# A change to a kernel

A Trainium2 kernel in raw Bass. Each change is traced through the code before it is run; then its result is given, and at the end why.

## The inputs

From the reference program:

~~~python
D_MODEL = 1024
BATCH = 1
SEQ = 512
DEPTH = 2
MEM_LEN = 256
EPS = 1e-6
NEG_INF = -1e30
FORCE_SCORE = 1e4
POOL_WIDTH = D_MODEL // 2
POOL_WINDOWS = (2, 4, 8, 16)
POOL_GROUPS = len(POOL_WINDOWS)
POOL_GROUP_DIM = POOL_WIDTH // POOL_GROUPS
DN_WIDTH = D_MODEL - POOL_WIDTH
DN_HEAD_DIM = 128
DN_HEADS = DN_WIDTH // DN_HEAD_DIM
DN_CONV = 4
DN_CHUNK = 64
A_SIZES = (POOL_WIDTH, DN_WIDTH, DN_WIDTH, DN_WIDTH, DN_WIDTH, DN_HEADS, DN_HEADS)
IN_A_COLS = POOL_WIDTH + 4 * DN_WIDTH + 2 * DN_HEADS
NSA_HEAD_DIM = 64
NSA_HEADS = D_MODEL // NSA_HEAD_DIM
NSA_GROUPS = 4
NSA_REP = NSA_HEADS // NSA_GROUPS
NSA_KV = NSA_GROUPS * NSA_HEAD_DIM
CMP_LEN = 32
CMP_STRIDE = 16
CMP_HIDDEN = 2 * NSA_HEAD_DIM
SLC_LEN = 64
SLC_TOP = 16
WINDOW = 512
NSA_QBLOCK = 32
C_SIZES = (D_MODEL, NSA_KV, NSA_KV, NSA_KV, NSA_KV, NSA_KV, NSA_KV, 3 * NSA_HEADS)
IN_C_COLS = D_MODEL + 6 * NSA_KV + 3 * NSA_HEADS
XA_HEADS = 4
XA_HEAD_DIM = D_MODEL // XA_HEADS
FF_DIM = 4 * D_MODEL
def setup_inputs(seed=0):
    out = dict(first_inputs(seed))
    for name, value in second_inputs(seed + 1).items():
        if name != "x":
            out[name + "_2"] = value
    return out
def setup_inputs(seed=0):
    import zlib
    import numpy as np
    out = dict(_drawn_inputs(seed))
    spreads = {}
    factors = {'c_pe_k': 8.0,
     'xa_ln': 8.0,
     'xa_mem_ln': 4.777,
     'a_q_gain_2': 8.0,
     'a_k_gain_2': 8.0,
     'a_sinks_2': 8.0,
     'b_conv_b_2': 8.0,
     'c_gamma_2': 8.0}
    for name, (base, spread) in spreads.items():
        noise = np.random.default_rng([zlib.crc32(name.encode()), seed]).standard_normal(out[name].shape)
        drawn = base * np.exp(spread * noise) if base else spread * noise
        out[name] = jnp.asarray(drawn.astype(out[name].dtype))
    for name, factor in factors.items():
        out[name] = (out[name] * factor).astype(out[name].dtype)
    return out
~~~

## The kernel

This version passes the check below. Parts that the changes do not touch are left out, as marked.

~~~python
from contextlib import ExitStack
import concourse.bass as bass
from concourse import mybir
F32 = mybir.dt.float32
U32 = mybir.dt.uint32
ALU = mybir.AluOpType
ACT = mybir.ActivationFunctionType
AX = mybir.AxisListType
P = 128
D = 1024
KB = D // P
T1 = 512
META = 16
T2 = T1 + META
# ... lines 15 to 18 left out
NT2 = (T2 + P - 1) // P
# ... lines 20 to 41 left out
LEVELS = [1, 2, 4, 8, 16, 32, 64]
# ... lines 43 to 47 left out
CONST_AT = {}
# ... lines 49 to 58 left out
PARAM_AT = {}
# ... lines 60 to 64 left out
NARROW = {"beta": (0, 4), "alpha": (4, 4), "nsa_gate": (8, 48), "ig": (56, 8), "fg": (64, 8)}
N_NARROW = 72
# ... lines 67 to 71 left out
    before = list(NORM.values())[-1]["group0"] if NORM else 0
# ... lines 73 to 84 left out
_norm("final", 8, 1)
_norm("A0", 8, 1)
_norm("A0_qk", 1, 10)
_norm("B", 8, 1)
_norm("B_h", 2, 8)
_norm("C", 8, 1)
_norm("C_o", 1, 8)
# ... lines 92 to 102 stand in the diff
def normed(name):
    return NORM[name]["group0"] + NORM[name]["groups"]
def rooted(name):
    return NORM[name]["index"] + 1
def spread_before(name):
    return sum(N["groups"] for N in NORM.values() if N["groups"] > 1 and N["index"] < NORM[name]["index"])
# ... lines 109 to 113 left out
def build(nc, x_in, mem_in, meta_in, w_tiles, w_narrow, w_cmp, consts, pick_halves, params, out, stop=None):
    ctx = ExitStack()
    with ctx:
# ... lines 117 to 123 left out
        Z = sb("Z", [P, 32 * T2])
        AUX = sb("AUX", [P, 20 * T2])
# ... lines 126 to 128 left out
        nar = sb("nar", [P, KB, N_NARROW])
# ... lines 130 to 132 left out
        def K(name, a=0, b=None):
            at, w = CONST_AT[name]
            return cst[:, at + a:at + (w if b is None else b)]
        def K2(name, width):
            at = CONST_AT[name][0]
            return cst[:, at:at + width]
        def Q(name, a=0, b=None):
            at, w = PARAM_AT[name]
            return par[:, at + a:at + (w if b is None else b)]
        def blocks(buf, T, at=0, n=None):
# ... lines 143 to 145 left out
        X1, X2 = blocks(xn, T1, 0, 8), blocks(xn, T2, 0, 8)
        A1, A2 = blocks(AUX, T1, 0, 20), blocks(AUX, T2, 0, 20)
# ... lines 148 to 156 left out
        lin_done = sem("lin_done")
# ... lines 158 to 163 left out
        norm_rows = sem("norm_rows")
        xn_whole = sem("xn_whole")
        norm_bc = sem("norm_bc")
        norm_done = sem("norm_done")
        dve_step = sem("dve_step")
        act_step = sem("act_step")
        t_ps = sem("t_ps")
        t_sb = sem("t_sb")
        mile = sem("mile")
# ... lines 173 to 193 left out
        hg_diff, hg_exp, hg_mul, hg_ps, hg_att, hg_end, hg_endexp, hg_k, hg_act = (
            sem(n) for n in ("hg_diff", "hg_exp", "hg_mul", "hg_ps", "hg_att", "hg_end", "hg_endexp", "hg_k", "hg_act"))
        hg_kt, hg_ktsb, hg_o, hg_osb, hg_ds, hg_st = (
            sem(n) for n in ("hg_kt", "hg_ktsb", "hg_o", "hg_osb", "hg_ds", "hg_st"))
        IO_LOADS = 5
        per = {"delta": 24, "mem0": 4, "nsa": 22, "mem1": 4, "win0": 9, "mlstm": 25, "hgrn": 10}
        STEPS_BY = {n: sum(list(per.values())[:i + 1]) for i, n in enumerate(per)}
        SLOPE = [2.0 ** (-8.0 * (h + 1) / 16) for h in range(16)]
        N_S, N_BANK = 4, 3
# ... lines 203 to 221 left out
        gate_rows = AUX[:, 9528:10040]
# ... lines 223 to 225 left out
        def nsa_jobs():
            jobs = []
# ... lines 228 to 255 left out
        def memory_jobs():
            jobs = []
            for h in range(4):
                for i in range(4):
                    q = slice(P * i, P * i + P)
                    jobs.append(dict(nq=P, nk=MEM, scale=1.0 / 16, group=h * 4 + i, first=True, last=True, gate=None,
                                     slope=None, tab=None, sink=None,
                                     scores=[(Z1[:, 2 * h + e, q], xk[:, 2 * h + e, :]) for e in range(2)],
# ... lines 264 to 268 left out
        def window_jobs(layer):
            jobs = []
# ... lines 271 to 292 left out
        for name, jobs in STAGES:
# ... lines 294 to 338 left out
        ML_USES = ["row", "row", "piece"]
# ... lines 340 to 343 left out
        def ml_bank(n, kind="row"):
            at = [i for i, k in enumerate(ML_USES) if k == kind][n - 1]
            return PX[:, at % 2, :]
        def last_of_half(j, c):
            return j == max(J for J, C, _a, _e in ML_PIECES if C == c)
        AC = AUX[:, 0:8 * T2].rearrange("p (h t) -> p h t", h=8)
# ... lines 350 to 352 left out
        kD = [Z[:, hz + T2 * (2 + j):hz + T2 * (3 + j)] for j in range(2)]
        EQ = [Z[:, hz + T2 * (4 + j):hz + T2 * (5 + j)] for j in range(4)]
        h0 = hz + 8 * T2
# ... lines 356 to 361 stand in the diff
            return [(0, 0, T)] if T <= 512 else [(0, 0, T // 2), (1, T // 2, T)]
        def norm_spec(name):
            L = lambda n, i, w=8: [Q(n, w * i + b, w * i + b + 1) for b in range(w)]
            r1b, r2b = [res1[:, b, :] for b in range(8)], [resid[:, b, :] for b in range(8)]
            x1b, x2b = [X1[:, b, :] for b in range(8)], [X2[:, b, :] for b in range(8)]
            if name == "a":
                return r1b, x1b, L("a_ln", 0), 1.0 / D, T1
            if name == "c":
                return r1b, x1b, L("c_ln", 0), 1.0 / D, T1
            if name[:2] in ("xa", "ff"):
                return r1b, x1b if name[:2] == "xa" else [A1[:, 8 + b, :] for b in range(8)], L(name[:2] + "_ln", int(name[2])), 1.0 / D, T1
            if name[:3] == "mem":
                return ([memx[:, b, :] for b in range(8)], [memn[:, b, :] for b in range(8)],
                        L("xa_mem_ln", int(name[3])), 1.0 / D, MEM)
            if name == "final":
                return r1b, r1b, L("final_ln", 0), 1.0 / D, T1
            if name in ("A0", "B", "C", "A1"):
                return r2b, x2b, L("norm_gain", ("A0", "B", "C", "A1").index(name)), 1.0 / D, T2
            if name == "dn_qk":
                bl = [A1[:, b, :] for b in range(8)]
                return bl, bl, [float(P) ** -0.5] * 4 + [1.0] * 4, 1.0, T1
            if name == "dn_o":
                bl = [A1[:, 4 + b, :] for b in range(4)]
                return bl, bl, [Q("o_norm")] * 4, 1.0 / P, T1
            if name in ("A0_qk", "A1_qk"):
                i = int(name[1])
                bl = [Z2[:, b, :] for b in range(10)]
                return bl, bl, [Q("q_gain", i, i + 1)] * 8 + [Q("k_gain", i, i + 1)] * 2, 1.0 / 64, T2
            if name == "B_h":
                bl = [Z2[:, 16 + b, :] for b in range(16)]
                return bl, bl, L("b_h_gain", 0, 16), 1.0 / 256, T2
            if name == "C_o":
                bl = [Z2[:, b, :] for b in range(8)]
                return bl, bl, L("c_o_gain", 0), 1.0 / P, T2
# ... lines 396 to 419 left out
        def lin_src(name):
            T = LIN[name]["T"]
# ... lines 422 to 441 left out
        last_tile = LIN[LAST_LIN[LAYERS[-1]]]["tile0"] + LIN[LAST_LIN[LAYERS[-1]]]["tiles"]
# ... lines 443 to 447 left out
        def factors(name):
            T = norm_spec(name)[-1]
            return std_buf[:, NORM[name]["index"] % 2, 0:T]
        block = ctx.enter_context(nc.Block())
        @block.sync
        def _(sp):
# ... lines 454 to 467 left out
        def _(pe):
            nt = [0]
            def t_step():
                n = nt[0]
                nt[0] += 1
                if n >= 4:
                    pe.wait_ge(t_sb, n - 3)
                return PX[:, n % 4, :]
            def norm(name, ready=()):
                src, dst, gain, inv, T = norm_spec(name)
                N = NORM[name]
                G = N["groups"]
                at = 2 * (N["index"] % 2)
# ... lines 481 to 515 left out
            def linear(name, ready):
                L = LIN[name]
                T, ks = L["T"], L["ks"]
                src = lin_src(name)
# ... lines 520 to 522 left out
                with pe.Fori(0, L["tiles"] // step) as i:
                    for t in range(step):
                        kc = t % ks
                        pe.wait_ge(ring_in[t % 2], (L["tile0"] // 2 + t // 2 + 1) * 16 + i * (8 * step))
# ... lines 527 to 535 left out
            def attention(name):
                jobs, J0, G0 = JOBS[name], job0[name], group0[name]
                pe.wait_ge(t_sb, nt[0])
                def scores(n):
                    job, J = jobs[n], J0 + n
                    if J >= N_BANK:
                        pe.wait_ge(sc_max if TABLED[J - N_BANK] else sc_exp, J - N_BANK + 1)
                    for e, (q, k) in enumerate(job["scores"]):
                        mm = pe.matmul(sc_bank[J % N_BANK][0:job["nq"], 0:job["nk"]], q, k, start=e == 0,
                                       stop=e == len(job["scores"]) - 1)
                    mm.then_inc(sc_ps, 1)
                def turn(n):
                    job, J = jobs[n], J0 + n
                    pe.wait_ge(sc_nrm, J + 1)
                    if J >= N_BANK:
                        pe.wait_ge(pt_sb, J - N_BANK + 1)
                    nq = job["nq"]
                    for c, (k0, kn, _) in enumerate(job["chunks"]):
                        mm = pe.transpose(pt_bank[J % N_BANK][0:kn, P * c:P * c + nq], Sbuf[J % N_S][0:nq, k0:k0 + kn],
                                          ident[0:nq, 0:nq])
                    mm.then_inc(pt_ps, 1)
                def values(n):
                    job, J = jobs[n], J0 + n
                    G = G0 + job["group"]
                    pe.wait_ge(pt_sb, J + 1)
                    if job["first"] and G >= 2:
                        pe.wait_ge(o_done, G - 1)
                    nq = job["nq"]
                    for e in range(len(job["chunks"][0][2])):
                        for c, (k0, kn, v) in enumerate(job["chunks"]):
                            mm = pe.matmul(PL[:, 2 * (G % 2), P * e:P * e + nq], v[e],
                                           PTbuf[J % N_BANK][0:kn, P * c:P * c + nq],
                                           start=job["first"] and c == 0,
# ... lines 569 to 581 stand in the diff
                for name in ("beta", "alpha"):
                    at, w = NARROW[name]
                    ps = t_step()
                    for k in range(KB):
                        mm = pe.matmul(ps[0:w, 0:T1], nar[:, k, at:at + w], X1[:, k, :], start=k == 0, stop=k == KB - 1)
                    mm.then_inc(t_ps, 1)
                pe.wait_ge(mile, 1)
                for g in range(4):
                    ps = t_step()
                    pe.matmul(ps, Q("pool_w", P * g, P * g + P), pool_y[:, g, :], start=True, stop=True).then_inc(t_ps, 1)
                norm("dn_qk")
                pe.wait_ge(norm_done, normed("dn_qk"))
                pe.wait_ge(mile, 2)
                for row in (rb, rg):
                    for h in range(H4):
                        ps = t_step()
                        pe.matmul(ps, K("pick", P * h, P * h + P)[0:4, :], row[0:4, 0:T1], start=True,
                                  stop=True).then_inc(t_ps, 1)
# ... lines 600 to 602 left out
                    mm.then_inc(t_ps, 1)
# ... lines 604 to 675 left out
            def memory(l, before):
# ... lines 677 to 681 left out
                pe.wait_ge(norm_std, rooted(f"xa{l}"))
                pe.wait_ge(psum_free, evacuated(f"xq{l}"))
                for j in range(2):
                    for q in range(2):
# ... lines 686 to 688 left out
                        mm.then_inc(t_ps, 1)
                attention(f"mem{l}")
                linear(f"xo{l}", [(o_done, group0[f"mem{l}"] + 16)])
            def feed_forward(l):
                norm(f"ff{l}")
                linear(f"f1{l}", [(norm_done, normed(f"ff{l}"))])
                linear(f"f2{l}", [(ff_hid, 32 * (l + 1))])
# ... lines 696 to 707 stand in the diff
                    pe.matmul(ps, K("half_swap"), Z1[:, blk, :], start=True, stop=True).then_inc(t_ps, 1)
                pe.wait_ge(t_sb, nt[0])
                pe.wait_ge(cmp_in, 16)
                for x in range(2):
# ... lines 712 to 719 left out
                    mm.then_inc(t_ps, 1)
                for blk in (14, 18):
                    for j in range(4):
                        ps = t_step()
# ... lines 724 to 729 stand in the diff
                        pe.matmul(ps, K("half_swap"), Z1[:, blk + b, :], start=True, stop=True).then_inc(t_ps, 1)
                ps = t_step()
                for i in range(4):
                    mm = pe.transpose(ps[:, 48 * i:48 * i + 48], gate_rows[0:48, P * i:P * i + P], ident[0:48, 0:48])
                mm.then_inc(t_ps, 1)
                ps = t_step()
                pe.matmul(ps[:, 0:124], Q("w2_k"), hid[:, 0, :], start=True, stop=True).then_inc(t_ps, 1)
# ... lines 737 to 739 left out
                mm.then_inc(t_ps, 1)
                attention("nsa")
                linear("c_out", [(o_done, group0["nsa"] + 32)])
            def window(i):
# ... lines 744 to 748 left out
                pe.wait_ge(norm_done, normed(n + "_qk"))
# ... lines 750 to 770 left out
            def mlstm():
# ... lines 772 to 775 left out
                for name in ("ig", "fg"):
                    at, w = NARROW[name]
# ... lines 778 to 818 left out
                def values(h, p):
                    j, c, a, e = ML_PIECES[p]
                    w = min(P, T2 - P * j)
                    if p == 0 and h:
                        pe.wait_ge(ml_sb, h)
                        pe.wait_ge(ml_den, h)
                    pe.wait_ge(ml_p, NP * h + p + 1)
                    o = c * (T2 // 2)
                    pw = Dbuf[h % 2][0:w, Doff[j] + a - P * j:Doff[j] + e - P * j]
                    fl = dict(start=j == 0, stop=last_of_half(j, c))
                    for x in range(2):
                        pe.matmul(PL[:, 2 * x + c, a - o:e - o], vt_b[0:w, j, 256 * h + P * x:256 * h + P * x + P],
                                  pw, **fl)
                    mm = pe.matmul(PX[:, 2 + c, a - o:e - o], K("ones")[0:w, :], pw, **fl)
                    if p == NP - 1:
                        mm.then_inc(ml_acc, 1)
# ... lines 835 to 854 left out
            def hgrn():
# ... lines 856 to 869 left out
                NL = len(LEVELS) + 1
# ... lines 871 to 893 left out
                def output(h, c):
                    if c == 0:
                        pe.wait_ge(hg_att, NL * (h + 1))
                        pe.wait_ge(hg_ktsb, h + 1)
                    w = min(P, T2 - P * c)
                    m = NT2 * h + c
                    if m >= 2:
                        pe.wait_ge(hg_osb, m - 1)
                    o = PL[:, 1 + 2 * (m % 2), 0:w]
                    pe.wait_ge(hg_st, (NT2 - 1) * h + c) if m else None
                    if c:
                        pe.matmul(o, SH[(c - 1) % 2], qA[h % 2][:, P * c:P * c + w], start=True, stop=False)
                    pe.matmul(o, vt_c[0:w, c, P * h:P * h + P], attH[h % 2][0:w, c, 0:w],
                              start=c == 0, stop=True).then_inc(hg_o, 1)
                    if c < NT2 - 1:
                        pe.matmul(PL[:, 2, 0:P], kTt[h % 2][:, c, :], vt_c[:, c, P * h:P * h + P],
                                  start=True, stop=True).then_inc(hg_ds, 1)
# ... lines 911 to 942 left out
        def _(act):
# ... lines 944 to 950 left out
            def t_step():
                n = nt[0]
                nt[0] += 1
                act.wait_ge(t_ps, n + 1)
                return PX[:, n % 4, :]
# ... lines 956 to 961 left out
            def norm(name, ready):
                src, dst, gain, inv, T = norm_spec(name)
                N = NORM[name]
# ... lines 965 to 970 left out
                        act.wait_ge(lin_done, 2 * LIN[host]["tile0"] + 1)
# ... lines 972 to 991 left out
            def gate(name, func):
                L = LIN[name]
                T = L["T"]
                with act.Fori(0, L["tiles"] // 2) as i:
                    for r in range(4):
                        act.wait_ge(lin_done, 2 * L["tile0"] + r + 1 + i * 4)
                        act.wait_ge(gate_done, GATE0[name] + r - 1 + i * 4)
                        act.activation(pair(gate_tmp[:, r % 2, 0:T], T), psb(PL, 2 * (r % 2), T), func).then_inc(psum_free, 1)
            def attention(name):
                jobs, J0 = JOBS[name], job0[name]
                def exps(n):
# ... lines 1003 to 1008 left out
                    if job["tab"] is not None:
                        src, scale = Sbuf[b], -1.0
                    else:
                        src, scale = sc_bank[J % N_BANK], job["scale"]
                        if J >= N_S:
                            act.wait_ge(pt_ps, J - N_S + 1)
                    act.activation(Sbuf[b][0:nq, 0:job["nk"]], src[0:nq, 0:job["nk"]], ACT.Exp, scale=scale,
                                   bias=nm[b][0:nq], accum_out=sm[b][0:nq]).then_inc(sc_exp, 1)
                def turned(n):
                    job, J = jobs[n], J0 + n
                    nq, b = job["nq"], J % N_BANK
                    act.wait_ge(pt_ps, J + 1)
                    if J >= N_BANK:
                        act.wait_ge(pv_done, J - N_BANK + 1)
                    full = [c for c, ch in enumerate(job["chunks"]) if ch[1] == P]
                    rest = [c for c, ch in enumerate(job["chunks"]) if ch[1] < P]
                    parts = ([(0, len(full), P)] if full else []) + [(c, 1, job["chunks"][c][1]) for c in rest]
                    for m, (c, w, kn) in enumerate(parts):
# ... lines 1027 to 1037 stand in the diff
            def delta(ready):
                norm("a", ready)
                for b in range(12):
                    act.wait_ge(conv_done, b + 1)
                    act.activation(A1[:, b, :], A1[:, b, :], ACT.Silu).then_inc(conv_act, 1)
                ps = t_step()
                act.activation(rb[0:4, 0:T1], ps[0:4, 0:T1], ACT.Sigmoid).then_inc(t_sb, 1)
                ps = t_step()
                step(act.activation(r1[0:4, 0:T1], ps[0:4, 0:T1], ACT.Identity, bias=Q("dt_bias")[0:4]))
                act.activation(r2[0:4, 0:T1], ps[0:4, 0:T1], ACT.Abs, bias=Q("dt_bias")[0:4]).then_inc(t_sb, 1)
                act.wait_ge(t_sb, nt[0])
# ... lines 1049 to 1051 left out
                for g in range(4):
                    ps = t_step()
                    act.activation(X1[:, g, :], ps, ACT.Identity, scale=Q("pool_scale", g, g + 1)).then_inc(t_sb, 1)
                norm("dn_qk", [(conv_act, 12)])
                for dstB, dstC in ((betaB, beC), (gcB, gcC)):
                    for h in range(H4):
                        ps = t_step()
                        act.activation(dstB[:, h, :], ps, ACT.Copy).then_inc(t_sb, 1)
                    ps = t_step()
                    act.activation(dstC, ps[:, 0:16].rearrange("p (c h) -> p c h", c=4), ACT.Copy).then_inc(t_sb, 1)
                act.wait_ge(t_sb, nt[0])
# ... lines 1063 to 1077 left out
                for c in range(4):
# ... lines 1079 to 1083 left out
                    act.activation(A1[:, 4:8, P * c:P * c + P], PX[:, 2, :].rearrange("p (h d) -> p h d", h=4),
# ... lines 1085 to 1087 left out
            def memory(l, ready):
                norm(f"mem{l}", ready + [(mem_sem, 16 * (l + 1))])
                norm(f"xa{l}", [])
                for j in range(2):
                    for q in range(2):
                        ps = t_step()
                        act.activation(xvt[:, j, 512 * q:512 * q + 512], ps, ACT.Copy).then_inc(t_sb, 1)
# ... lines 1095 to 1102 stand in the diff
                    ps = t_step()
                    act.activation(two[0:64, x, g, :], Z1[0:64, 8 + b, :], ACT.Copy)
                    act.activation(two[64:128, x, g, 0:T1 - 1], ps[64:128, 1:T1], ACT.Copy)
                    act.activation(two[0:64, x, g + 1, :], ps[0:64, :], ACT.Copy)
                    act.activation(two[64:128, x, g + 1, 0:T1 - 1], Z1[64:128, 8 + b, 1:T1], ACT.Copy).then_inc(t_sb, 1)
                for x in range(2):
                    ps = t_step()
                    step(act.activation(pecol[:, x:x + 1], ps[:, 124:125], ACT.Copy))
                    act.activation(hid[:, x, :], ps[:, 0:124], ACT.Silu, bias=pecol[:, x:x + 1]).then_inc(t_sb, 1)
                act.wait_ge(pads, 1)
                for vp in (vpad_s, vpad_w):
                    for j in range(4):
# ... lines 1115 to 1120 stand in the diff
                        act.activation(Z1[:, blk + b, :], ps, ACT.Copy).then_inc(t_sb, 1)
                ps = t_step()
                step(act.activation(gates, ps[:, 0:192].rearrange("p (i g) -> p i g", i=4), ACT.Copy))
                act.activation(gates[:, 0, 0:46:3], gates[:, 0, 0:46:3], ACT.Identity, scale=K("cmp_any", 0, 1)
                               ).then_inc(t_sb, 1)
                ps = t_step()
                act.activation(ck, ps[:, 0:124], ACT.Copy).then_inc(t_sb, 1)
                ps = t_step()
                act.activation(cvpad[0:NCMP, :, 64:128], ps[0:NCMP, 0:256].rearrange("p (g c) -> p g c", g=4),
                               ACT.Copy).then_inc(t_sb, 1)
                attention("nsa")
            def window(i, ready):
# ... lines 1133 to 1136 left out
                for j in range(NT2):
                    w = min(P, T2 - P * j)
                    ps = t_step()
                    act.activation(vpad_a[0:w, j, :, 64:128], ps[0:w, 0:256].rearrange("p (g c) -> p g c", g=4),
                                   ACT.Copy).then_inc(t_sb, 1)
                for b in range(2):
                    for c, a, e in halves(T2):
                        ps = t_step()
                        act.activation(Z2[:, 28 + b, a:e], ps[:, 0:e - a], ACT.Copy).then_inc(t_sb, 1)
                attention(f"win{i}")
                gate(n + "_z", ACT.Silu)
            def mlstm(ready):
# ... lines 1149 to 1203 left out
            def hgrn(ready):
# ... lines 1205 to 1225 left out
                NL = len(LEVELS)
                def ends(h):
                    act.wait_ge(hg_end, h + 1)
                    act.activation(qA[h % 2][:, P:T2], AC[:, h, P:T2], ACT.Exp)
                    act.activation(kD[h % 2][:, 0:T1], kD[h % 2][:, 0:T1], ACT.Exp).then_inc(hg_endexp, 1)
# ... lines 1231 to 1234 left out
                def output(h, c):
                    w = min(P, T2 - P * c)
                    m = NT2 * h + c
                    act.wait_ge(hg_o, m + 1)
                    act.activation(Z2[:, h, P * c:P * c + w], PL[:, 1 + 2 * (m % 2), 0:w], ACT.Copy).then_inc(hg_osb, 1)
# ... lines 1240 to 1285 left out
        def _(dve):
            own = [0]
            def counted(ins):
                own[0] += 1
                ins.then_inc(dve_step, 1)
# ... lines 1291 to 1295 left out
            def mark(ins):
                ins.then_inc(mile, 1)
                nmile[0] += 1
            def add_squares(name, b):
                N, T = NORM[name], norm_spec(name)[-1]
                dve.wait_ge(norm_sq, N["block0"] + b + 1)
                if b >= 2:
                    dve.wait_ge(norm_sq_used, N["block0"] + b - 1)
                dve.tensor_tensor(acc_buf[:, 0:T], acc_buf[:, 0:T], sq_buf[:, (N["block0"] + b) % 4, 0:T],
# ... lines 1305 to 1313 stand in the diff
                    add_squares(name, 7)
            def norm(name):
                src, dst, gain, inv, T = norm_spec(name)
                N = NORM[name]
                rows = P if N["groups"] == 1 else 20 if "_qk" in name and name[0] == "A" else N["groups"]
                rs = std_buf[0:rows, N["index"] % 2, 0:T]
                if name in PREPARED_IN and PREPARED_IN[name] is None:
                    dve.wait_ge(norm_done, normed("final"))
                    for b in range(8):
                        prepare(name, b)
                dve.wait_ge(norm_std, rooted(name))
# ... lines 1325 to 1331 stand in the diff
                        dve.wait_ge(norm_bc, spread_before(name) + g + 1)
                        rs = psb(PX, 2 * (g % 2), T)
                    for b in range(N["per"]):
                        i = g * N["per"] + b
                        o, x = (dst[i], src[i]) if N["groups"] == 1 else (pair(dst[i], T), pair(src[i], T))
                        ins = dve.scalar_tensor_tensor(o, x, gain[i], rs, ALU.mult, ALU.mult)
                    ins.then_inc(norm_done, 1)
            def from_psum(name, d, ps):
                kind, by = evac(name)[0], SCALED_BY.get(name)
                f = pair(factors(by), LIN[name]["T"]) if by else None
                if kind == "add":
                    ins = dve.tensor_tensor(d, d, ps, ALU.add)
                elif kind == "relu2":
                    ins = dve.scalar_tensor_tensor(d, ps, 0.0, f, ALU.max, ALU.mult)
                elif by:
                    ins = dve.tensor_tensor(d, ps, f, ALU.mult)
# ... lines 1348 to 1350 left out
            def copy_out(name, u):
                L = LIN[name]
                dve.wait_ge(lin_done, 2 * (L["tile0"] + (u // 2) * L["ks"] + L["ks"] - 1) + u % 2 + 1)
# ... lines 1354 to 1367 left out
            def linear(name, first=0):
# ... lines 1369 to 1371 left out
                L = LIN[name]
                kind, dst = evac(name)
# ... lines 1374 to 1377 left out
                    with dve.Fori(first, L["tiles"] // per) as i:
                        for r in range(nu):
                            dve.wait_ge(lin_done, 2 * (L["tile0"] + (r // 2) * ks + ks - 1) + r % 2 + 1 + i * (2 * per))
# ... lines 1381 to 1388 left out
                    with dve.Fori(0, L["tiles"] // per) as i:
# ... lines 1390 to 1393 left out
            def attention(name):
                jobs, J0, G0 = JOBS[name], job0[name], group0[name]
                def bias_max(n):
# ... lines 1397 to 1404 left out
                    src = sc_bank[J % N_BANK][0:nq, 0:nk]
# ... lines 1406 to 1424 left out
                def output(n):
                    job, J = jobs[n], J0 + n
                    if not job["last"]:
                        return
                    G = G0 + job["group"]
                    dve.wait_ge(pv_done, J + 1)
# ... lines 1431 to 1443 stand in the diff
                    ins = dve.scalar_tensor_tensor(d[:, s:T], src[:, 0:T - s], w(3 - s), d[:, s:T], ALU.mult, ALU.add)
                    if s < 3:
                        step(ins)
                ins.then_inc(conv_done, 1)
            def delta():
                norm("a")
                wa, wb = A1[:, 12:16, :], A1[:, 16:20, :]
                def window_sum(lv):
                    src, dst = [(Z1[:, 0:4, :], wa), (wa, wb), (wb, wa), (wa, wb)][lv]
                    g, sh = slice(lv, 4), 1 << lv
                    counted(dve.tensor_copy(dst[:, g, 0:sh], src[:, g, 0:sh]))
                    step(dve.tensor_tensor(dst[:, g, sh:], src[:, g, sh:], src[:, g, 0:T1 - sh], ALU.add))
# ... lines 1456 to 1530 left out
                for c in range(4):
# ... lines 1532 to 1536 left out
                    for h in range(H4):
                        ins = dve.scalar_tensor_tensor(ST[:, h, :], ST[:, h, :], egB[:, h, P * c + P - 1:P * c + P],
# ... lines 1539 to 1563 left out
            def mlstm():
# ... lines 1565 to 1592 left out
                def normalised(h, part):
# ... lines 1594 to 1597 left out
                    else:
# ... lines 1599 to 1603 left out
                        ins = dve.tensor_tensor(o, o, den, ALU.mult)
# ... lines 1605 to 1607 left out
                for h in range(8):
                    D = Dbuf[h % 2]
# ... lines 1610 to 1629 left out
                    ins = dve.scalar_tensor_tensor(pair(den, T2), psb(PX, 2, T2), -1.0, pair(den, T2), ALU.mult, ALU.max)
# ... lines 1631 to 1638 left out
            def hgrn():
# ... lines 1640 to 1656 left out
                def decay_and_key(h):
# ... lines 1658 to 1660 left out
                    dve.tensor_scalar(AC[:, h, :], AC[:, h, :], 1e-19, None, ALU.max).then_inc(hg_diff, 1)
                    step(dve.tensor_scalar(s, s, -1.0, 1.0, ALU.mult, ALU.add))
                    counted(dve.tensor_scalar(s, s, omlb[:, h:h + 1], None, ALU.mult))
                def cumulate(h):
                    dve.wait_ge(hg_exp, h + 1)
                    for c in range(NT2):
                        w = min(P, T2 - P * c)
                        cs = slice(P * c, P * c + w)
                        ins = dve.tensor_tensor_scan(AC[:, h, cs], S2[:, 0, cs], AC[:, h, cs], 0.0, ALU.mult, ALU.add)
                    return ins
                for u in range(LIN["C_in"]["units"]):
# ... lines 1672 to 1676 left out
                    if 12 <= u < 19:
                        counted(cumulate(u - 12))
                    if u == 19:
                        mark(cumulate(7))
# ... lines 1681 to 1710 stand in the diff
                    _, El, Eu = views(L, EQ[n % 4])
                    _, kl, _u = views(L, Z2[:, 8 + h, :])
                    _, _l, qu = views(L, Z2[:, h, :])
                    counted(dve.tensor_tensor(El, El, kl, ALU.mult))
                    dve.tensor_tensor(Eu, Eu, qu, ALU.mult).then_inc(hg_mul, 1)
                def fill(h, v):
                    m = (NL + 1) * h + v
                    dve.wait_ge(hg_ps, m + 1)
                    ps, att = PX[:, 2 * (m % 2), :].rearrange("p (c t) -> p c t", c=4), attH[h % 2]
                    if v == 0:
                        if h >= 2:
                            dve.wait_ge(hg_o, NT2 * (h - 1))
                        counted(dve.tensor_tensor(att[:, 0:4, :], ps, K("ident").rearrange("p (a t) -> p a t", a=1)
                                                  .broadcast_to([P, 4, P]), ALU.mult))
                        dve.tensor_tensor(att[0:META, 4, 0:META], PX[0:META, 2 * (m % 2) + 1, 0:META],
                                          K("ident")[0:META, 0:META], ALU.mult).then_inc(hg_att, 1)
# ... lines 1727 to 1731 left out
                    ins = dve.copy_predicated(att[:, 0:4, :], mk.rearrange("p (a t) -> p a t", a=1)
                                              .broadcast_to([P, 4, P]), ps)
                    if LEVELS[v - 1] < META:
                        counted(ins)
                        ins = dve.copy_predicated(att[0:META, 4, 0:META], mk[0:META, 0:META],
                                                  PX[0:META, 2 * (m % 2) + 1, 0:META])
                    ins.then_inc(hg_att, 1)
                def state(h, c):
                    dve.wait_ge(hg_ds, (NT2 - 1) * h + c + 1)
                    if c == 0:
                        dve.tensor_copy(SH[0], PL[:, 2, 0:P]).then_inc(hg_st, 1)
                    else:
# ... lines 1744 to 1760 stand in the diff
                            if n == NL + 2:
# ... lines 1762 to 1769 stand in the diff
                norm("C_o")
                linear("C_z")
                linear("C_out")
            dve.wait_ge(io_in, 16 * IO_LOADS)
            dve.sem_inc(gate_done, 2)
            for layer in LAYERS:
# ... lines 1776 to 1795 left out
                elif layer == "final":
                    norm("final")
                elif layer in ("win0", "win1"):
                    window(int(layer[3]))
                elif layer == "mlstm":
                    mlstm()
                else:
# ... lines 1803 to 1816 stand in the diff
            if "nsa" in LAYERS:
                pool.wait_ge(norm_rows, rooted("mem0"))
                pool.wait_ge(norm_done, normed("mem0"))
                pool.dma_start(w1, w_cmp).then_inc(cmp_in, 16)
                pool.wait_ge(psum_free, evacuated("f20"))
# ... lines 1822 to 1828 stand in the diff
            for i in range(2):
                if f"win{i}" in LAYERS:
                    if i == 0:
                        pool.wait_ge(norm_done, normed("final"))
                    else:
# ... lines 1834 to 1844 stand in the diff
    c = {}
    c["ident"] = np.eye(P)
# ... lines 1847 to 1873 left out
def kernel(**inputs):
# ... lines 1875 to 1878 left out
    def tiles(w):
# ... lines 1880 to 1928 left out
~~~

## The check

Each version is built for the chip and then run in the instruction-level simulator with its race detector on. The run must end, and the outputs must be finite and agree with the reference within bounds. A version can fail by a data race, a semaphore race, a deadlock, NaN or inf, wrong values, a read of memory that it has not written, or a refusal by the build. The simulator fills memory that was never written with NaN and refuses most reads of bytes that still belong to an earlier tile. The race detector takes semaphore waits and drains, with what follows from them, as order. Queue order serves between TensorE's matmuls and transposes, except in the row-tile case below; on another engine it does not order a compute instruction's write after an earlier compute instruction's read, whatever the distance. It also counts as data races, when nothing orders them, two engines on one PSUM bank and 32-partition quadrant, reads included; two matmuls from different row tiles of one tiling mode into one bank and quadrant; and two Pool instructions in which different Q7 cores both read or both write the same 16 partitions, the cores being counted from each operand's start partition. A wait on an engine's compute instruction covers its earlier compute instructions. Most reads of SBUF or PSUM bytes last written under another tensor's name are refused, padding included.

## Change 1, to the kernel above

~~~diff
--- before.py
+++ after.py
@@ -92,11 +92,11 @@
 _norm("A1", 8, 1)
 _norm("A1_qk", 1, 10)
 PREPARED_IN = {"mem0": "a_out", "xa0": "xv0", "ff0": "xo0", "c": "f20", "mem1": "c_out", "xa1": "xv1", "ff1": "xo1",
-               "A0": None, "B": "A0_out", "C": "B_out", "A1": "C_out"}
+               "final": "f21", "A0": None, "B": "A0_out", "C": "B_out", "A1": "C_out"}
 SCALED_BY = {"xk0": "mem0", "xv0": "mem0", "xq0": "xa0", "f10": "ff0", "c_in": "c", "xk1": "mem1", "xv1": "mem1",
              "xq1": "xa1", "f11": "ff1", "A0_in": "A0", "B_in": "B", "C_in": "C", "A1_in": "A1"}
 LAYER_OF = {"mem0": "mem0", "xa0": "mem0", "ff0": "ff0", "c": "nsa", "mem1": "mem1", "xa1": "mem1", "ff1": "ff1",
-            "A0": "win0", "B": "mlstm", "C": "hgrn", "A1": "win1"}
+            "final": "final", "A0": "win0", "B": "mlstm", "C": "hgrn", "A1": "win1"}
 WHOLE = {"c": "c_in", "A0": "A0_in", "B": "B_in", "C": "C_in", "A1": "A1_in"}
 def whole(name):
     return list(WHOLE).index(name) + 1
@@ -356,6 +356,10 @@
         attH = [Z[:, h0 + 640 * j:h0 + 640 * (j + 1)].rearrange("p (c t) -> p c t", c=5) for j in range(2)]
         kTt = [Z[:, h0 + 1280 + 512 * j:h0 + 1792 + 512 * j].rearrange("p (c t) -> p c t", c=4) for j in range(2)]
         SH = [Z[:, h0 + 2304 + 128 * j:h0 + 2432 + 128 * j] for j in range(2)]
+        def views(L, x):
+            n = (T2 if L < META else T1) // (2 * L)
+            v = x[:, 0:n * 2 * L].rearrange("p (n u l) -> p n u l", u=2, l=L)
+            return n, v[:, :, 0, :], v[:, :, 1, :]
         def psb(Pt, b, T):
             return Pt[:, b, 0:T] if T <= 512 else Pt[:, b:b + 2, 0:T // 2]
         def halves(T):
@@ -569,13 +573,14 @@
                                            stop=job["last"] and c == len(job["chunks"]) - 1)
                     mm.then_inc(pv_done, 1)
                 scores(0)
-                for n in range(len(jobs) + 2):
-                    if n + 1 < len(jobs):
-                        scores(n + 1)
-                    if 1 <= n <= len(jobs):
-                        turn(n - 1)
-                    if n >= 2:
-                        values(n - 2)
+                scores(1)
+                for n in range(len(jobs) + 3):
+                    if n + 2 < len(jobs):
+                        scores(n + 2)
+                    if 2 <= n < len(jobs) + 2:
+                        turn(n - 2)
+                    if n >= 3:
+                        values(n - 3)
             def delta():
                 norm("a")
                 linear("a_in", [(norm_done, normed("a"))])
@@ -696,12 +701,6 @@
             def nsa():
                 norm("c")
                 linear("c_in", [(norm_done, normed("c"))])
-                at, w = NARROW["nsa_gate"]
-                ps = t_step()
-                pe.wait_ge(xn_whole, whole("c"))
-                for k in range(KB):
-                    mm = pe.matmul(ps[0:w, 0:T1], nar[:, k, at:at + w], X1[:, k, :], start=k == 0, stop=k == KB - 1)
-                mm.then_inc(t_ps, 1)
                 pe.wait_ge(psum_free, evacuated("c_in"))
                 for blk in (8, 9, 10, 11):
                     ps = t_step()
@@ -724,6 +723,12 @@
                         for b in range(2):
                             mm = pe.transpose(ps[:, P * b:P * b + P], Z1[:, blk + b, P * j:P * j + P], ident)
                         mm.then_inc(t_ps, 1)
+                at, w = NARROW["nsa_gate"]
+                ps = t_step()
+                pe.wait_ge(xn_whole, whole("c"))
+                for k in range(KB):
+                    mm = pe.matmul(ps[0:w, 0:T1], nar[:, k, at:at + w], X1[:, k, :], start=k == 0, stop=k == KB - 1)
+                mm.then_inc(t_ps, 1)
                 for blk in (12, 16):
                     for b in range(2):
                         ps = t_step()
@@ -1027,11 +1032,11 @@
                         v = lambda x: x[0:kn, P * c:P * (c + w)].rearrange("p (c q) -> p c q", c=w)[:, :, 0:nq]
                         ins = act.activation(v(PTbuf[b]), v(pt_bank[b]), ACT.Copy)
                     ins.then_inc(pt_sb, 1)
-                for n in range(len(jobs) + 1):
+                for n in range(len(jobs) + 2):
                     if n < len(jobs):
                         exps(n)
-                    if n >= 1:
-                        turned(n - 1)
+                    if n >= 2:
+                        turned(n - 2)
             def mark(ins):
                 ins.then_inc(amile, 1)
                 am[0] += 1
@@ -1095,8 +1100,6 @@
                 attention(f"mem{l}")
             def nsa(ready):
                 norm("c", ready)
-                ps = t_step()
-                act.activation(gate_rows[0:48, :], ps[0:48, :], ACT.Sigmoid).then_inc(t_sb, 1)
                 act.wait_ge(psum_free, evacuated("c_in"))
                 for b in range(4):
                     x, g = b // 2, 2 * (b % 2)
@@ -1115,6 +1118,8 @@
                         ps = t_step()
                         act.activation(vp[:, j, :, 64:128], ps[:, 0:256].rearrange("p (g c) -> p g c", g=4),
                                        ACT.Copy).then_inc(t_sb, 1)
+                ps = t_step()
+                act.activation(gate_rows[0:48, :], ps[0:48, :], ACT.Sigmoid).then_inc(t_sb, 1)
                 for blk in (14, 18):
                     for b in range(2):
                         ps = t_step()
@@ -1305,9 +1310,10 @@
                                   ALU.add).then_inc(norm_sq_used, 1)
             def prepare(name, b):
                 src, dst, gain, inv, T = norm_spec(name)
-                ins = dve.tensor_scalar(dst[b], src[b], gain[b], None, ALU.mult)
-                if b == 7:
-                    ins.then_inc(norm_done, 1)
+                if name != "final":
+                    ins = dve.tensor_scalar(dst[b], src[b], gain[b], None, ALU.mult)
+                    if b == 7:
+                        ins.then_inc(norm_done, 1)
                 if b >= 2:
                     add_squares(name, b - 1)
                 if b == 7:
@@ -1325,7 +1331,7 @@
                 dve.reciprocal(rs, rs).then_inc(norm_rows, 1)
                 if N["groups"] == 1:
                     dve.wait_ge(norm_rows, rooted(name))
-                if name in PREPARED_IN:
+                if name in PREPARED_IN and name != "final":
                     return
                 for g in range(N["groups"]):
                     if N["groups"] > 1:
@@ -1431,13 +1437,13 @@
                     for e, o in enumerate(job["outs"]):
                         ins = dve.tensor_copy(o, PL[:, 2 * (G % 2), P * e:P * e + job["nq"]])
                     ins.then_inc(o_done, 1)
-                for n in range(len(jobs) + 3):
+                for n in range(len(jobs) + 4):
                     if n < len(jobs):
                         bias_max(n)
                     if 1 <= n <= len(jobs):
                         normalise(n - 1)
-                    if n >= 3:
-                        output(n - 3)
+                    if n >= 4:
+                        output(n - 4)
             def conv(src, d, w, T):
                 step(dve.tensor_scalar(d, src, w(3), None, ALU.mult))
                 for s in range(1, 4):
@@ -1681,30 +1687,10 @@
                 dve.wait_ge(mile, 7)
                 dve.wait_ge(t_sb, STEPS_BY["hgrn"])
                 NL = len(LEVELS)
-                def ends(h):
-                    if h >= 2:
-                        dve.wait_ge(hg_kt, h - 1)
-                        dve.wait_ge(hg_o, NT2 * (h - 1))
-                    A = AC[:, h, 0:T1].rearrange("p (c t) -> p c t", t=P)
-                    dve.tensor_tensor(kD[h % 2][:, 0:T1].rearrange("p (c t) -> p c t", t=P),
-                                      A[:, :, P - 1:P].broadcast_to([P, 4, P]), A, ALU.subtract).then_inc(hg_end, 1)
                 def decayed_ends(h):
                     dve.wait_ge(hg_endexp, h + 1)
                     counted(dve.tensor_tensor(qA[h % 2][:, P:T2], qA[h % 2][:, P:T2], Z2[:, h, P:T2], ALU.mult))
                     dve.tensor_tensor(kD[h % 2][:, 0:T1], kD[h % 2][:, 0:T1], Z2[:, 8 + h, 0:T1], ALU.mult).then_inc(hg_k, 1)
-                def views(L, x):
-                    n = (T2 if L < META else T1) // (2 * L)
-                    v = x[:, 0:n * 2 * L].rearrange("p (n u l) -> p n u l", u=2, l=L)
-                    return n, v[:, :, 0, :], v[:, :, 1, :]
-                def diff(n):
-                    h, L = n // NL, LEVELS[n % NL]
-                    if n >= 4:
-                        dve.wait_ge(hg_ps, (NL + 1) * ((n - 4) // NL) + (n - 4) % NL + 2)
-                    cnt, Al, Au = views(L, AC[:, h, :])
-                    _, El, Eu = views(L, EQ[n % 4])
-                    m = Al[:, :, L - 1:L].broadcast_to([P, cnt, L])
-                    counted(dve.tensor_tensor(El, m, Al, ALU.subtract))
-                    dve.tensor_tensor(Eu, Au, m, ALU.subtract).then_inc(hg_diff, 1)
                 def times(n):
                     h, L = n // NL, LEVELS[n % NL]
                     dve.wait_ge(hg_exp, 8 + n + 1)
@@ -1744,17 +1730,12 @@
                         dve.wait_ge(hg_st, (NT2 - 1) * h + c)
                         dve.scalar_tensor_tensor(SH[c % 2], SH[(c - 1) % 2], eA[:, h, c:c + 1], PL[:, 2, 0:P],
                                                  ALU.mult, ALU.add).then_inc(hg_st, 1)
-                ends(0)
-                diff(0)
-                diff(1)
                 for h in range(8):
                     for v in range(1, NL + 1):
                         n = NL * h + v - 1
                         if v == 1 and h:
                             fill(h - 1, NL)
                         times(n)
-                        if n + 2 < NL * 8:
-                            diff(n + 2)
                         if v == 1:
                             decayed_ends(h)
                         if h and 3 <= v < 2 + NT2:
@@ -1762,8 +1743,6 @@
                                 dve.wait_ge(amile, 7)
                             state(h - 1, v - 3)
                         fill(h, v - 1)
-                        if v == NL and h < 7:
-                            ends(h + 1)
                 fill(7, NL)
                 for c in range(NT2 - 1):
                     state(7, c)
@@ -1803,14 +1782,42 @@
                     hgrn()
         @block.gpsimd
         def _(pool):
-            def finish_norm(name):
+            def finish_norm(name, b):
                 L = LIN[WHOLE[name]]
-                dst = norm_spec(name)[1]
-                pool.wait_ge(lin_done, 2 * (L["tile0"] + L["tiles"]))
-                pool.wait_ge(norm_rows, rooted(name))
-                for d in dst:
-                    ins = pool.tensor_tensor(d, d, factors(name), ALU.mult)
-                ins.then_inc(xn_whole, 1)
+                if b == 0:
+                    pool.wait_ge(lin_done, 2 * (L["tile0"] + L["tiles"]))
+                    pool.wait_ge(norm_rows, rooted(name))
+                d = norm_spec(name)[1][b]
+                ins = pool.tensor_tensor(d, d, factors(name), ALU.mult)
+                if b == 7:
+                    ins.then_inc(xn_whole, 1)
+            def hgrn():
+                NL = len(LEVELS)
+                def ends(h):
+                    if h >= 2:
+                        pool.wait_ge(hg_kt, h - 1)
+                        pool.wait_ge(hg_o, NT2 * (h - 1))
+                    A = AC[:, h, 0:T1].rearrange("p (c t) -> p c t", t=P)
+                    pool.tensor_tensor(kD[h % 2][:, 0:T1].rearrange("p (c t) -> p c t", t=P),
+                                      A[:, :, P - 1:P].broadcast_to([P, 4, P]), A, ALU.subtract).then_inc(hg_end, 1)
+                def diff(n):
+                    h, L = n // NL, LEVELS[n % NL]
+                    if n >= 4:
+                        pool.wait_ge(hg_ps, (NL + 1) * ((n - 4) // NL) + (n - 4) % NL + 2)
+                    cnt, Al, Au = views(L, AC[:, h, :])
+                    _, El, Eu = views(L, EQ[n % 4])
+                    m = Al[:, :, L - 1:L].broadcast_to([P, cnt, L])
+                    pool.tensor_tensor(El, m, Al, ALU.subtract)
+                    pool.tensor_tensor(Eu, Au, m, ALU.subtract).then_inc(hg_diff, 1)
+                pool.wait_ge(mile, 7)
+                pool.wait_ge(t_sb, STEPS_BY["hgrn"])
+                ends(0)
+                for n in range(NL * 8):
+                    diff(n)
+                    if n % NL == 1 and n > NL:
+                        ends(n // NL)
+                    if n % NL == 5:
+                        finish_norm("C", n // NL)
             if "mem0" in LAYERS:
                 pool.wait_ge(mile, 4)
                 pool.dma_start(memx, mem_in).then_inc(mem_sem, 16)
@@ -1822,7 +1829,8 @@
                 nc.gpsimd.memset(vpad_s, 0.0)
                 nc.gpsimd.memset(vpad_w, 0.0)
                 nc.gpsimd.memset(cvpad, 0.0).then_inc(pads, 1)
-                finish_norm("c")
+                for b in range(8):
+                    finish_norm("c", b)
             if "mem1" in LAYERS:
                 pool.wait_ge(o_done, group0["nsa"] + 32)
                 pool.dma_start(memx, mem_in).then_inc(mem_sem, 16)
@@ -1834,11 +1842,13 @@
                         pool.wait_ge(psum_free, evacuated("C_out"))
                     pool.dma_start(pick64, pick_halves).then_inc(pick_in, 16)
                     nc.gpsimd.memset(vpad_a, 0.0).then_inc(pads, 1)
-                    finish_norm(f"A{i}")
+                    for b in range(8):
+                        finish_norm(f"A{i}", b)
                 if i == 0 and "mlstm" in LAYERS:
-                    finish_norm("B")
+                    for b in range(8):
+                        finish_norm("B", b)
                 if i == 0 and "hgrn" in LAYERS:
-                    finish_norm("C")
+                    hgrn()
 def _constants():
     import numpy as np
     p = np.arange(P)
~~~

### Trace

1. Hunks in order.
- Tables: `PREPARED_IN` and `LAYER_OF` gain "final" (host `f21`).
- `views` moves to builder scope.
- PE `attention`: scores lead by 2, `turn(n - 2)`, `values(n - 3)`. Banks `sc_bank`, `pt_bank`, PL 0 and 2.
- PE and ACT `nsa`: the gate t_step moves behind the `vpad` steps (`gate_rows`, X1, PX).
- ACT `attention`: `turned(n - 2)`.
- DVE `prepare` and `norm`: "final" skips the early scale and keeps the late one (`norm_done`).
- DVE `attention`: `output(n - 4)`.
- DVE `hgrn`: `ends` and `diff` removed (`hg_end`, `hg_diff`, kD, EQ).
- Pool: `finish_norm(name, b)` per block, and a new `hgrn()`.

2. Attention, first trips (J0 = 0). PE issues scores 0, 1, then 2 at n=0. At n=1, scores(3) waits for `sc_exp` (or `sc_max`) >= 1. At n=2, scores(4) waits for 2, then turn(0) waits for `sc_nrm` >= 1. DVE reaches normalise(0) in its trip 1, after bias_max(1), and scores(1) is already issued. ACT runs exps 0, 1, 2, then turned(0), so exps(1) precedes any wait on a transpose. Trip 2 goes through.

3. Middle trip n. PE scores(n+2) needs exps(n-1), which needs bias_max(n-1) and, for the Sbuf slot, turn(n-5). The turn was issued in PE trip n-3. turn(n-2) needs normalise(n-2), in DVE trip n-1, whose bias_max(n-1) needs scores(n-1), from PE trip n-3. values(n-3) needs turned(n-3), in ACT trip n-1. Can one-job groups (the memory stage) lock? values(J) waits for `o_done` >= G-1, which is output(J-2) in DVE trip J+2. That trip needs scores(J+2), from PE trip J, and values(J-2), from PE trip J+1. values(J) sits in PE trip J+3. No cycle.

4. Reuse distances. A score bank is 3 jobs old and guarded by `J - N_BANK + 1`. PTbuf is rewritten by turned(J) after `pv_done` >= J-2. `pt_bank` is rewritten after `pt_sb` >= J-2. PL is guarded by `o_done`. None depends on the loop offset. nm and sm come back after 4 jobs, and normalise(J) follows exps(J). The head of `bias_max` is left out and unchanged.

5. Last trips. With len jobs, turn covers n = 2..len+1, values 3..len+2, turned 2..len+1, output 4..len+3. Each job is handled once.

6. nsa step order. PE: 4 half-swaps, 2 compression steps, 8 value steps, gate, 4 half-swaps, gate transpose, 2 last ones = 22, equal to `per["nsa"]`. ACT has 4, 2, 8, gate, 4, 1, 1, 1. The two match.

7. Is `gate_rows` written before PE transposes it? Gate is local step 14 and the transpose step 19. `t_step` waits for `t_sb` >= n-3 = 16, covering steps 0 to 15, so the sigmoid has landed with one step to spare.

8. Is PX free for the first step now that the `xn_whole` wait has moved? PE waits for `psum_free` at `evacuated("c_in")`. Those evacuations scale by `factors("c")`, hence follow `norm_rows` and ACT's read of the norm's bank. Ordered.

9. Is X1 intact at the later gate matmul? The matmul still waits for `xn_whole`. Where `two`, `hid` and the rest lie is left out, so an alias with xn cannot be tested. `gate_rows` is now live for a subset of its former span, so no new clobber arises there.

10. "final". `prepare` adds squares 1 to 7 during f21 and writes no scaled block. Scaling early would have been wrong, as src and dst are both res1 and ACT squares it. After `norm_std` and the `norm_rows` wait, the loop scales in place and increments `norm_done` once; the early increment is skipped too, so `normed("final")` is met once. A0 then waits for it. Could ACT wait for all of f21 before squaring, while DVE waits for squares within f21? ACT's dispatch and the ready list are left out; the same path serves "c" inside f20, so the printed lines show no cycle. This stays open as a risk.

11. Pool `hgrn`, start. Pool waits for `mile` >= 7 and `t_sb` >= `STEPS_BY["hgrn"]`, the same two waits DVE had. The u == 19 `mark(cumulate(7))` covers every earlier scan, so AC is ready. The 10 steps of t_sb include the value transposes, so blocks they read are free for kD and EQ.

12. `hg_diff` now has two incrementing engines. Can a wait be met by either? DVE gives 8 first; cumulate(7) waits for `hg_exp` >= 8, which ACT gives after consuming these. Pool starts after cumulate(7). Waits up to 8 see only DVE, waits at 8+n+1 need Pool's. No semaphore race.

13. Pool order. Old DVE: diff(0), diff(1), ..., diff(8) and ends(1) in trip n=6. New: diff(8), then `n % NL == 1 and n > NL` gives ends(1); n=15 gives ends(2); n=50 gives ends(7). With ends(0) that is 8, in the same relative order, so ACT's order of waits still fits. ends(2) waits for `hg_kt` >= 1 and `hg_o` >= 5; the last state for head 0 falls at v=6 of h=1, n=12, and diffs up to 15 are already out. No cycle.

14. EQ reuse. diff(4) waits for `hg_ps` >= 2, the matmul of level 0; diff(11) waits for 8+0+2 = 10, the matmul of n=7. PE's read follows DVE's `times` and ACT's exp, so one wait orders all. The two Pool writes are disjoint halves starting at partition 0, both inputs are SBUF, so each Q7 core stays on its 16 partitions, as the Trainium skill's GPSIMD Engine Reference says of elementwise work. No Pool operand is in PSUM.

15. Waits removed from DVE: `hg_kt`, `hg_o`, `hg_ps`. Does another DVE write need them? `decayed_ends` waits for `hg_endexp`, after ACT, after Pool's `ends`. `times` waits for `hg_exp`, after Pool's `diff`. `fill` at v=0 has its own `hg_o` wait. SH[0] at state(h,0) follows `hg_ds`, issued by PE behind `hg_st` >= 4h, which covers state(h-1,3)'s read. All are covered. The waits in the hidden part of `fill` are unchanged.

16. `finish_norm("C", b)` runs at n = 5, 12, ..., 54, eight blocks with b=7 inside the 56 trips. The lin_done and norm_rows waits at b=0 serve later blocks. `factors("C")` has the parity of A1, not of C_o; A1's std comes after C_out, behind C_z's use of the whole xn. Does PE want `xn_whole` before the loop? C_z's PE lines are left out; DVE comes to `linear("C_z")` only after `norm("C_o")`, and the loop uses PL banks, so it fits at the end.

17. Shapes: `views` for L=8 gives 528/16 = 33 pairs, L=16 gives 16, L=64 gives 4. kD is viewed as 4 x 128. All are in bounds.

18. Weighing: no printed fault. Riskiest new access is Pool's write of EQ, closed by the `pool.wait_ge(hg_ps, ...)` line, followed by the late gate transpose, closed by `t_sb` >= n-3. Residual risks are hidden aliases of xn and ACT's ready list for "final". The forecast is a pass.

Verdict before the run: it passes the check (chance of passing: 77 in 100).

### Result

The version passed the check.

## Why change 1 passed

A near version deadlocked:

~~~text
DeadlockException: Deadlock detected!
simulate(): machine quiescent with 47 timeline(s) still parked — deadlock:
  core 0 I-11303: parked on SemWait { wait: SyncWait { sync_type: semaphore, id: 166, ant_name: Some("hg_diff"), wait_mode: sem_ge_imm, wait_value: Some(21), wait_reg: None }, receive_overhead_ns: 8 }
  core 0 I-17422: parked on SemWait { wait: SyncWait { sync_type: semaphore, id: 167, ant_name: Some("hg_exp"), wait_mode: sem_ge_imm, wait_value: Some(21), wait_reg: None }, receive_overhead_ns: 7 }
[cut]
~~~

From that version to this one:

~~~diff
--- before.py
+++ after.py
@@ -1815,6 +1815,6 @@
                 for n in range(NL * 8):
                     diff(n)
-                    if n % NL == 4 and n // NL < 7:
-                        ends(n // NL + 1)
+                    if n % NL == 1 and n > NL:
+                        ends(n // NL)
                     if n % NL == 5:
                         finish_norm("C", n // NL)
~~~

The weakest place is where Pool's one queue puts `ends(h)`, because it waits on late results. With T2 = 528, NT2 is 5, so `ends(2)` waits for `hg_kt` >= 1 and `hg_o` >= 5. The fifth output of head 0 needs `hg_st` >= 4, that is `state(0, 3)`. DVE issues that at h=1, v=6, n=12, after `times(12)`, which waits for `hg_exp` >= 8+12+1 = 21.

The near version called `ends(2)` after diff(11). `hg_diff` then stood at 8+12 = 20, and diff(12) was queued behind the blocked `ends(2)`. The message fits: a wait for `hg_diff` 21 (likely ACT's exp of level step 12, its lines left out) and one for `hg_exp` 21, the value `times(12)` waits for. Pool's own parked wait is not among the printed lines; that it stood at `ends(2)` follows from the code.

Here `if n % NL == 1 and n > NL` puts `ends(2)` after diff(15). That diff itself needs `hg_ps` >= 8+4+2 = 14, the matmul of n=11, so it does not depend on n=12. Then `times(12)`, `state(0, 3)` and the fifth output can proceed. The old DVE order was the same: `ends(2)` in trip n=13, after diff(15). The rule, that in-order queues must not form a cycle of waits, comes from the code and the message.

On a chip. No chip run of this version is shown, and a pass in the simulator leaves that open.

The trace in hindsight. The forecast was right. Step 13 decided it: it ran the new Pool order, placed head 0's last state at n=12 and found diffs to 15 issued before `ends(2)`, the exact point on which the near version stopped. Step 18 nevertheless named the EQ write as the riskiest access, not this order. 

The pass settles, for the simulator, step 9's doubt over xn aliases, step 10's over ACT's order for "final", and step 16's over PE's `xn_whole` wait. Those three rested on left-out lines. So in part did step 4 (slots of nm and sm), step 8 (the bank freed by the norm) and step 13 (ACT's order of waits).

To carry over. When work moves from one in-order engine to another, place each moved block that waits on late results after every earlier-needed producer on the new queue, and trace the wait's full chain to the loop trip that satisfies it (here `hg_o` >= 5 back to n=12).
